# A change to a kernel

A Trainium2 kernel in raw Bass. Each change is traced through the code before it is run; then its result is given, and at the end why.

## The inputs

From the reference program:

~~~python
D_MODEL = 1024
BATCH = 1
SEQ = 512
DEPTH = 2
GRID_W = 64
CTX_LEN = 256
N_Q_HEADS = 8
N_KV_HEADS = 2
HEAD_DIM = 64
ATTN_WIDTH = N_Q_HEADS * HEAD_DIM
KV_WIDTH = N_KV_HEADS * HEAD_DIM
Q_BLOCK = 128
ROPE_THETA = 10000.0
POOL_WINDOWS = (2, 4, 8, 16)
N_POOL_GROUPS = 4
POOL_GROUP_DIM = 128
POOL_WIDTH = N_POOL_GROUPS * POOL_GROUP_DIM
MIX_IN_WIDTH = ATTN_WIDTH + 2 * KV_WIDTH + POOL_WIDTH
MIX_OUT_WIDTH = ATTN_WIDTH + POOL_WIDTH
CONV_WIDTH = D_MODEL
CONV_K = 3
N_EXPERTS = 16
EXPERT_FF = 1024
CAPACITY_FACTOR = 2
NORM_EPS = 1e-6
DEEPNORM_ALPHA = (2 * DEPTH) ** 0.25
DEEPNORM_BETA = (8 * DEPTH) ** -0.25
LRU_WIDTH = D_MODEL // 2
LRU_BLOCKS = 8
LRU_BLOCK = LRU_WIDTH // LRU_BLOCKS
CONV_WIDTH_2 = 4
LRU_C = 8.0
RET_HEADS = 8
RET_DIM = 64
RET_WIDTH = RET_HEADS * RET_DIM
RET_CHUNK = 128
RET_THETA = 10000.0
AB_IN = 2 * LRU_WIDTH + 4 * RET_WIDTH
AB_OUT = LRU_WIDTH + RET_WIDTH
NSA_HEADS = 16
NSA_KV_GROUPS = 4
NSA_HEAD_DIM = 64
CMP_LEN = 32
SLC_LEN = 64
def setup_inputs(seed=0):
    out = dict(first_inputs(seed))
    for name, value in second_inputs(seed + 1).items():
        if name != "x":
            out[name + "_2"] = value
    return out
def setup_inputs(seed=0):
    import zlib
    import numpy as np
    out = dict(_drawn_inputs(seed))
    spreads = {}
    factors = {'ctx': 8.0,
     'c_ctx': 3.017,
     'b_mod': 5.708,
     'q_norm_g': 8.0,
     'k_norm_g': 8.0,
     'pool_scale': 8.0,
     'attn_norm_2': 5.291,
     'gate_a_b_2': 8.0,
     'gate_x_b_2': 8.0,
     'cmp_pe_k_2': 64.0,
     'cmp_pe_v_2': 64.0,
     'ffn_norm_2': 5.931,
     'final_norm_2': 32.632}
    for name, (base, spread) in spreads.items():
        noise = np.random.default_rng([zlib.crc32(name.encode()), seed]).standard_normal(out[name].shape)
        drawn = base * np.exp(spread * noise) if base else spread * noise
        out[name] = __import__('jax').numpy.asarray(drawn.astype(out[name].dtype))
    for name, factor in factors.items():
        out[name] = (out[name] * factor).astype(out[name].dtype)
    return out
~~~

## The kernel

This version passes the check below. Parts that the changes do not touch are left out, as marked.

~~~python
from contextlib import ExitStack
from itertools import islice
import numpy as np
import concourse.bass as bass
from concourse import mybir
F32 = mybir.dt.float32
F32R = mybir.dt.float32r
ALU = mybir.AluOpType
ACT = mybir.ActivationFunctionType
AX = mybir.AxisListType.X
P = 128
D = 1024
S = 512
NT = S // P
NC = D // P
CTX = 256
# ... lines 17 to 37 left out
class Lane:
# ... lines 39 to 43 left out
    def wait_ge(self, sem, value):
        if value > self.seen.get(sem.name, 0):
            self.seen[sem.name] = value
            self.eng.wait_ge(sem, value)
# ... lines 48 to 63 left out
    def take(self, T, job, ring=(0, 8), n=1):
        lo, hi = ring
        at = -(-self.turn.get(ring, 0) // n) * n
        self.turn[ring] = at + n
        i = lo + at % (hi - lo)
        for b in range(i, i + n):
            if self.holder[b] is not None:
                freed = self.k.every("free", *self.holder[b])
                assert freed or self.k.counting, self.holder[b]
                for sem, value in freed:
                    T.wait_ge(sem, value)
            self.holder[b] = job
        self.place[job] = (i, n)
        return self.of(job)
    def of(self, job):
        i, n = self.place[job]
        return self.ap[:, i, :] if n == 1 else self.ap[:, i:i + n, :]
class Arena:
    def __init__(self, nc, offset, words):
        self.nc, self.offset, self.words, self.at, self.made = nc, offset, words, 0, 0
    def place(self, at, shape, dtype=F32):
# ... lines 85 to 102 left out
class Ring:
    def __init__(self, k, base, more):
        self.k, self.base, self.more, self.lent = k, base, more, []
# ... lines 106 to 125 left out
    def load(self, Y, key, src):
        self.load_parts(Y, key, src.shape[1], src.shape[2], [(slice(0, P), slice(0, src.shape[1]), src)])
    def load_parts(self, Y, key, chunks, cols, parts):
        assert chunks * cols <= SLOT
        i = self.slots.pop(0)
        self.slots.append(i)
        ap, sem = self.slot(i)
        if i in self.holder:
            Y.wait_ge(*self.k.at("weights used", self.holder[i]))
        self.holder[i] = key
        view = ap[:, 0:chunks * cols].rearrange("p (c n) -> p c n", c=chunks)
        self.count[i] = self.count.get(i, 0) + 16 * len(parts)
# ... lines 138 to 143 left out
class Units:
    def __init__(self, k, plan):
        self.k, self.plan = k, plan
        self.n0 = k.n_units
        k.n_units += len(plan)
        self.last_of = {key: i for i, (key, _, _) in enumerate(plan)}
    def __len__(self):
        return len(self.plan)
    def load(self, Y):
        got = set()
        for key, src, _ in self.plan:
# ... lines 155 to 157 left out
    def views(self, i):
        key, src, take = self.plan[i]
        view = take(self.k.ring.pieces[key])
        buf = self.k.unit_bufs[(self.n0 + i) % 2]
        c, n = view.shape[1], view.shape[2]
        return view, *(b[:, 0:c * n].rearrange("p (c n) -> p c n", c=c) for b in buf)
    def hi(self, A, i):
        view, hi, lo = self.views(i)
        A.wait_ge(*self.k.at("landed", self.plan[i][0]))
        A.wait_ge(*self.k.at("unit used", self.n0 + i - 2))
        act(A, hi, view, ACT.Copy, ("unit hi", self.n0 + i))
    def lo(self, V, i):
# ... lines 170 to 172 left out
        V.wait_ge(*self.k.at("unit hi", self.n0 + i))
        done = [("weights used", key)] if self.last_of[key] == i else []
        tt(V, lo, view, hi.bitcast(F32), ALU.subtract, ("unit split", self.n0 + i), *done)
    def ready(self, T, i):
        T.wait_ge(*self.k.at("unit split", self.n0 + i))
# ... lines 178 to 205 left out
def evac(lane, out, in_, *names):
    if lane.name == "act":
        act(lane, out, in_, ACT.Copy, *names)
    else:
        copy(lane, out, in_, *names)
def mm(T, out, lhsT, rhs, start, stop, *names):
    ins = T.eng.matmul(out, lhsT, rhs, start=start, stop=stop)
    if names:
        ins.then_inc(*T.mark(*names))
def mm3(T, out, lhsT, rhs, start, stop, *names):
    (lh, ll), (rh, rl) = lhsT, rhs
    mm(T, out, lh, rh, start, False)
    mm(T, out, lh, rl, False, False)
    mm(T, out, ll, rh, False, stop, *names)
# ... lines 220 to 259 left out
class Kernel:
# ... lines 261 to 268 left out
        self.T, self.V, self.A, self.G, self.Y = (
            Lane(self, n, self.sem(f"{n}_done")) for n in ("pe", "dve", "act", "pool", "sync"))
        self.psum = Psum(self, ctx.enter_context(nc.psum_tensor("psum", [P, 8, HALF], F32))[:, :, :])
# ... lines 272 to 281 left out
        self.arena = Arena(nc, nc.sbuf_base - 4 * words, low)
# ... lines 283 to 296 left out
    def note(self, name, sem, value):
        if self.counting:
            self.table.setdefault(name, []).append((sem, value))
        else:
            assert (sem, value) in self.table[name], name
    def at(self, *name):
        got = self.table.get(name)
        if got is None:
            assert self.counting or name[0] == "unit used" and name[1] < 0, name
            return self.T.sem, 0
        assert len(got) == 1, name
        return got[0]
    def every(self, *name):
        return self.table.get(name, [])
# ... lines 311 to 320 left out
def rows(w, c0, c1, n0, n1):
    return w[c0 * P:c1 * P, n0:n1].rearrange("(c p) n -> p c n", p=P)
def long_rows(w, i):
    return w[HALF * i:HALF * (i + 1), :].rearrange("(p c) n -> p c n", p=P)
def long_chunk(c):
    return slice(HALF * (c // 4) + c % 4, HALF * (c // 4 + 1), 4)
def column_units(name, w, n0, n1):
    plan = []
    for m0 in range(n0, n1, HALF):
        m1 = min(m0 + HALF, n1)
        for u0 in range(0, m1 - m0, 256):
            u1 = min(u0 + 256, m1 - m0)
            plan.append(((name, m0), rows(w, 0, NC, m0, m1), lambda v, u0=u0, u1=u1: v[:, :, u0:u1]))
    return plan
def chunk_units(name, w, c0, c1, n0, n1):
    plan = []
    for p0 in range(c0, c1, 8):
        p1 = min(p0 + 8, c1)
        for u0 in range(0, p1 - p0, 4):
            u1 = min(u0 + 4, p1 - p0)
            plan.append(((name, p0, n0), rows(w, p0, p1, n0, n1), lambda v, u0=u0, u1=u1: v[:, u0:u1, :]))
# ... lines 342 to 346 left out
def feature_bank(k, T, units, i, j, x, job, last, ring=(0, 8), chunk=None):
    hi, lo = units.ready(T, i)
    s = slice(j * P, (j + 1) * P)
    bank = k.psum.take(T, job, ring)
    for c in range(NC):
# ... lines 352 to 354 left out
        if c == NC - 1 and last:
            names.append(("unit used", units.n0 + i))
        mm3(T, bank[:, 0:S], (hi[:, c, s], lo[:, c, s]), (x[0][:, c, :], x[1][:, c, :]), c == 0, c == NC - 1, *names)
def feature_pe(k, T, units, x, job, chunk=None):
    at = 0
# ... lines 360 to 364 left out
def token_pe(k, T, units, tiles, job, width, total, ring=(0, 8), between=None):
    banks = []
    c0 = 0
    for i in range(len(units)):
        hi, lo = units.ready(T, i)
        n = hi.shape[1]
        for t, x in enumerate(tiles):
            if i == 0:
                banks.append(k.psum.take(T, job(t), ring))
            for c in range(c0, c0 + n):
                names = []
                if c == c0 + n - 1 and t == len(tiles) - 1:
                    names.append(("unit used", units.n0 + i))
                if c == total - 1:
                    names.append(("full", *job(t)))
# ... lines 380 to 383 left out
def tile_parts(x, t):
    s = slice(t * P, (t + 1) * P)
# ... lines 386 to 402 left out
class Modulation(Nothing):
    HALVES = 6 * D // HALF
    SCALES = (2, 3, 8, 9)
    def __init__(self, k, layer, m, ring):
        self.k, self.layer, self.m, self.ring = k, layer, m, ring
        self.key = ("mod", layer)
        self.steps = self.HALVES
# ... lines 410 to 417 left out
    def products(self, T, j, ring=None):
# ... lines 419 to 422 left out
        bank = k.psum.take(T, (*self.key, j), ring or self.ring)
        for r in range(2):
            for g in range(4):
                c = 4 * r + g
                names = [("full", *self.key, j), ("weights used", (*self.key, j))] if c == 7 else []
                mm(T, bank[32 * g:32 * g + 32, :], m["cond"][:, c, :], w[:, c, :], r == 0, r == 1, *names)
    def part(self, j):
        return self.m["part"][:, j % 2, :]
    def sums(self, T, i, ring=None):
# ... lines 432 to 434 left out
        bank = k.psum.take(T, (*self.key, "sum", i), ring or self.ring)
        for n in range(4):
            names = [("full", *self.key, "sum", i)] if n == 3 else []
            s = slice(n, HALF, 4) if 6 <= i < 10 else slice(n * P, (n + 1) * P)
            tr(T, k, bank[:, n * P:(n + 1) * P], self.part(i)[:, s], *names)
    def part_out(self, lane, j, before=None):
# ... lines 441 to 444 left out
        evac(lane, self.part(j), k.psum.of((*self.key, j)), ("free", *self.key, j))
# ... lines 446 to 452 left out
        bank = k.psum.of((*self.key, "sum", i)).rearrange("p (n g r) -> p n r g", n=4, g=4)
# ... lines 454 to 456 left out
    def step_sync(self, Y, j):
        if j < self.steps:
            self.load_half(Y, j)
    def step_pe(self, T, j):
        if j < self.steps:
            self.products(T, j)
        if 0 < j <= self.steps:
            self.sums(T, j - 1)
    def step_act(self, A, j):
        if j < self.steps:
            self.part_out(A, j, j - 2 if j > 1 else None)
    def step_dve(self, V, j):
        if j == 0:
            self.bias_dve(V)
        if 0 < j <= self.steps:
            self.sum_out(V, j - 1)
class RoutedModulation(Modulation):
    BANKS = (3, 8)
    def __init__(self, k, layer, m, ring):
        super().__init__(k, layer, m, ring)
        self.steps = self.HALVES - 3
    def rest_sync(self, Y):
        self.load_half(Y, self.steps)
        self.k.ring.widen(Y, AttnInputs.KEY)
        for j in range(self.steps + 1, self.HALVES):
            self.load_half(Y, j)
    def first_pe(self, T):
        self.products(T, self.steps, (0, 7))
    def rest_pe(self, T):
        a, b, c = range(self.steps, self.HALVES)
# ... lines 487 to 491 left out
    def rest_act(self, A):
        for j in range(self.steps, self.HALVES):
            self.part_out(A, j, j - 2)
        A.wait_ge(*self.k.at("full", *self.key, "sum", self.HALVES - 1))
    def rest_dve(self, V):
        for j in range(self.steps, self.HALVES):
            self.sum_out(V, j)
class FirstModulation(Modulation):
# ... lines 500 to 518 left out
    def rest_act(self, A, j):
        self.part_out(A, j, {4: 0, 5: 1}.get(j, j - 2))
def inverse_root_a(V, out, in_, scale, *names):
    ts(V, out, in_, scale, EPS, ALU.mult, ALU.add, *names)
def spread_pe(k, T, key, diag, ring=(0, 7)):
    for half in range(2):
        T.wait_ge(*k.at("diag", key))
        T.wait_ge(*k.at("ones"))
        bank = k.psum.take(T, (key, "spread", half), ring)
        for i in range(4):
            names = [("full", key, "spread", half)] if i == 3 else []
            mm(T, bank[:, i * P:(i + 1) * P], k.ones, diag[:, 4 * half + i, :], True, True, *names)
class PostNorm(Nothing):
# ... lines 532 to 536 left out
        self.row, self.diag = k.arena(D), k.arena(NC, P)
# ... lines 538 to 547 left out
    def spread(self, lane, half):
        k = self.k
        lane.wait_ge(*k.at("full", self.key, "spread", half))
        evac(lane, self.row[:, half * HALF:(half + 1) * HALF], k.psum.of((self.key, "spread", half)),
# ... lines 552 to 554 left out
        job = (self.key, "out", t, half)
# ... lines 556 to 616 left out
        job = (self.key, "out", t, half)
        V.wait_ge(*self.k.at("full", *job))
        return self.k.psum.of(job)
    def norms_dve(self, V, after=None):
# ... lines 621 to 640 left out
def project_out_tile(k, T, key, xT, t, ring=(0, 7)):
    for half in range(2):
        T.wait_ge(*k.at("landed", (key, half)))
        w = k.ring.pieces[(key, half)]
        job = (key, "out", t, half)
        bank = k.psum.take(T, job, ring)
        for c in range(NC):
            names = [("full", *job)] if c == NC - 1 else []
            if c == NC - 1 and t == NT - 1:
                names.append(("weights used", (key, half)))
            mm(T, bank, xT[:, c, t * P:(t + 1) * P], w[:, c, :], c == 0, c == NC - 1, *names)
class MixerOut(Nothing):
    def __init__(self, k, key, before, m, w, xT, gain, bias, layer, heads=False, rest=None):
        self.k, self.key, self.before, self.w, self.xT, self.heads = k, key, before, w, xT, heads
# ... lines 655 to 657 left out
    def sync(self, Y):
# ... lines 659 to 662 left out
        for half in range(2):
            n = slice(half * HALF, (half + 1) * HALF)
            self.k.ring.load_parts(Y, (self.key, half), NC, HALF,
                                   [(slice(64 * i, 64 * i + 64), slice(0, 4), own[i, :, :, n]) for i in range(2)]
                                   + [(slice(0, P), slice(4, NC), self.w[HALF:D, n].rearrange("(c p) n -> p c n", p=P))])
# ... lines 668 to 743 left out
class AttnInputs(Nothing):
    KEY = "attn in"
    KV, FILL, TURN, Q = (0, 3), (2, 4), (0, 2), (4, 8)
    NK = (CTX + S) // P
    PAD = 16
    def __init__(self, k, m, first, cat):
        self.k, self.m, self.first = k, m, first
        self.qT, self.kT, self.v = k.arena(4, S), k.arena(CTX + S), k.arena(self.NK, P)
# ... lines 752 to 755 left out
        self.kn, self.st = k.arena(self.NK, P), k.arena(48)
# ... lines 757 to 779 left out
    def pool(self, G):
        k, d, m = self.k, self.k.dram, self.m
        self.first.pool(G)
        for i in range(2):
            if i:
                G.wait_ge(*k.at("landed", ("mod", 0, 2)))
            n = slice(i * HALF, (i + 1) * HALF)
# ... lines 787 to 797 left out
    def inputs(self, half):
        for c in range(4 * half, 4 * half + 4):
            for i, (x, parts) in enumerate(((self.m["catT"], self.uT), (self.m["raw_ctx"], self.ucT))):
# ... lines 801 to 804 left out
    def pe(self, T):
        k, f = self.k, self.first
        f.pair_pe(T, 0)
        run = k.psum.take(T, ("kv", "in"), self.KV, 3).rearrange("p b (t n) -> p (b t) n", t=2)
        for i in range(2):
# ... lines 810 to 812 left out
            for c in range(4 * i, 4 * i + 4):
                T.wait_ge(*k.at("u", c, 0))
                T.wait_ge(*k.at("u", c, 1))
                for n in range(self.NK):
                    names = []
                    if c % 4 == 3 and n == self.NK - 1:
                        names.append(("unit used", self.kv_units.n0 + i))
                        if i:
                            names.append(("full", "kv", "in"))
                    mm3(T, run[:, n, :], self.kv_tile(n, c), (hi[:, c % 4, :], lo[:, c % 4, :]), c == 0 and n % 2 == 0, c == NC - 1 and n % 2 == 1, *names)
        banks = [k.psum.take(T, ("q", "in", h), self.Q, 2) for h in range(2)]
        for i in range(2):
            hi, lo = self.q_units.ready(T, i)
            for t in range(NT):
                for c in range(4 * i, 4 * i + 4):
                    names = []
                    if c % 4 == 3 and t == NT - 1:
                        names.append(("unit used", self.q_units.n0 + i))
                    if c == NC - 1 and t % 2:
                        names.append(("full", "q", "in", t // 2))
                    s = slice(t * P, (t + 1) * P)
# ... lines 834 to 837 left out
        for i, (n0, n1) in enumerate(((0, 4), (4, self.NK))):
            bank = k.psum.take(T, ("k", "turned", i), self.TURN)
            for n in range(n0, n1):
                tr(T, k, bank[:, (n - n0) * P:(n - n0 + 1) * P], self.kn[:, n, :], *([("full", "k", "turned", i)] if n == n1 - 1 else []))
# ... lines 842 to 853 left out
    def act(self, A):
# ... lines 855 to 864 left out
        run = k.psum.of(("kv", "in")).rearrange("p b (t n) -> p (b t) n", t=2)
        A.wait_ge(*k.at("full", "kv", "in"))
        act(A, self.square[:, 0:self.NK * P].rearrange("p (t n) -> p t n", n=P), run[:, :, 0:P], ACT.Square, ("squared", "k"))
        act(A, self.v, run[:, :, P:2 * P], ACT.Copy, ("free", "kv", "in"))
# ... lines 869 to 880 left out
        for i, (n0, n1) in enumerate(((0, 4), (4, self.NK))):
            A.wait_ge(*k.at("full", "k", "turned", i))
            act(A, self.kT[:, n0 * P:n1 * P], k.psum.of(("k", "turned", i))[:, 0:(n1 - n0) * P], ACT.Copy, ("free", "k", "turned", i))
# ... lines 884 to 888 left out
        for t in range(NT):
            A.wait_ge(*k.at("full", "q", "turned", t))
            act(A, self.qT[:, :, t * P:(t + 1) * P], k.psum.of(("q", "turned", t)).rearrange("p (g q) -> p g q", g=4),
# ... lines 892 to 896 left out
        at = 0 if what == "k" else 16 + 16 * what[1]
# ... lines 898 to 902 left out
    def dve(self, V):
# ... lines 904 to 919 left out
        run = k.psum.of(("kv", "in")).rearrange("p b (t n) -> p (b t) n", t=2)
        V.wait_ge(*k.at("squared", "k"))
        st = self.stat("k", 12)
        reduce(V, st, self.square[:, 0:self.NK * P].rearrange("p (h d) -> p h d", d=DH), ALU.add)
# ... lines 924 to 926 left out
        st = st.rearrange("p (t h) -> p t h", h=2).unsqueeze(3).to_broadcast([P, self.NK, 2, DH])
        tt(V, self.kn.rearrange("p t (h d) -> p t h d", h=2), run[:, :, 0:P].rearrange("p t (h d) -> p t h d", h=2), st, ALU.mult,
# ... lines 929 to 931 left out
        tt(V, kn, kn, self.gk.unsqueeze(1).to_broadcast([P, 2 * self.NK, DH]), ALU.mult)
        self.turn(V, self.kn[:, 2:self.NK, :], 0, NT, 2, ("rotated", "k"))
# ... lines 934 to 954 left out
            f.sum_out(V, 5 + h)
        for j in range(7, 12):
            f.sum_out(V, j)
        V.end(self.KEY)
    def input_lo(self, V, c, i, x, hi, lo):
        V.wait_ge(*self.k.at("u hi", c, i))
        tt(V, lo, x, hi.bitcast(F32), ALU.subtract, ("u", c, i))
    def turn(self, V, x, t0, tiles, heads, *names):
        x = x.rearrange("p t (h d two) -> p t h d two", h=heads, two=2)
        n = tiles * heads * 32
        a, b = [self.half[:, i, 0:n].rearrange("p (t h d) -> p t h d", t=tiles, d=32) for i in range(2)]
        c, s = [y[:, t0:t0 + tiles, :].unsqueeze(2).to_broadcast([P, tiles, heads, 32]) for y in (self.cos, self.sin)]
        x0, x1 = x[:, :, :, :, 0], x[:, :, :, :, 1]
# ... lines 968 to 981 stand in the diff
        self.grp = k.arena(4, P)
        assert k.arena.at <= inputs.heads_end + 2 * NC * S + 2 * NC * CTX
        self.steps = [(g, t) for g in range(4) for t in range(NT)]
    def sync(self, Y):
        for j in range(self.filler.steps):
            self.filler.step_sync(Y, j)
    def pool(self, G):
        k, x, PAD = self.k, self.x, self.x.PAD
        k.fence(G, AttnInputs.KEY)
        k.loads(G, "groups", [(self.grp, k.dram["w_pool_grp"].rearrange("g c d -> c g d")), (self.p_scale, k.dram["pool_scale_cols"])])
        self.filler.pool(G)
        G.wait_ge(*k.at("loaded", "x"))
# ... lines 994 to 1002 left out
            means, own = x.dbl[:, (g + 1) % 2, 0:S], x.pad[:, g, PAD:PAD + S]
            tt(G, means, src[:, PAD - w2:PAD - w2 + S], x.inv[:, g, :], ALU.mult)
            tt(G, own, means, own, ALU.subtract, ("pooled", g))
        G.end(self.KEY)
    def last_of_group(self, n):
        return n >= 0 and self.steps[n][1] == NT - 1
    def pool_step(self, n):
        return (n - 6) // 2 if n in (6, 8, 10, 12) else None
    def pe(self, T):
        k = self.k
        k.fence(T, AttnInputs.KEY)
        last = len(self.steps)
# ... lines 1015 to 1025 stand in the diff
                T.wait_ge(*k.at("loaded", "groups"))
                bank = k.psum.take(T, ("p out", g), self.TURNED)
                mm(T, bank, self.grp[:, g, :], self.x.pad[:, g, self.x.PAD:self.x.PAD + S], True, True, ("full", "p out", g))
        T.end(self.KEY)
# ... lines 1030 to 1043 stand in the diff
        for k0 in range(0, self.NK, 4):
            if i and k0:
                break
            job = ("pt", n, i, k0)
            bank = k.psum.take(T, job, self.TURNED)
            blocks = [(i, k0 + j) for j in range(4)] if k0 == 0 else [(h, k0 + j) for h in range(2) for j in range(2)]
            for j, (h, kt) in enumerate(blocks):
                tr(T, k, bank[:, j * P:(j + 1) * P], self.prob[:, n % self.BUFS, h, kt * P:(kt + 1) * P],
                   *([("full", *job)] if j == 3 else []))
    def turned(self, lane, n, i, k0):
        k = self.k
# ... lines 1055 to 1077 stand in the diff
        last = len(self.steps)
        for n in range(last + 3):
            if 2 <= n < last + 2:
                self.turned(A, n - 2, 0, 0)
            if n < last:
                b = n % self.BUFS
                A.wait_ge(*k.at("max", n))
                if n >= self.BUFS:
                    A.wait_ge(*k.at("full", "pt", n - self.BUFS, 1, 0))
                for i in range(2):
                    act(A, self.prob[:, b, i, :], self.score_view(n)[:, i, :], ACT.Exp,
                        *([("exp", n), ("free", "scores", n)] if i else []),
                        bias=self.neg[:, b, i:i + 1], scale=1.0, accum_out=self.sum[:, b, i:i + 1])
            if self.last_of_group(n - 3):
                g = self.steps[n - 3][0]
                A.wait_ge(*k.at("full", "values", g))
                act(A, self.m["catT"][:, g, :], k.psum.of(("values", g)), ACT.Copy, ("free", "values", g))
# ... lines 1095 to 1102 left out
    def dve(self, V):
        k = self.k
        k.fence(V, AttnInputs.KEY)
        last = len(self.steps)
        for n in range(last + 2):
            if n < last:
                V.wait_ge(*k.at("full", "scores", n))
# ... lines 1110 to 1118 left out
    def normalise(self, V, n):
# ... lines 1120 to 1123 left out
        tt(V, pr, pr, sm.unsqueeze(2).to_broadcast([P, 2, self.N]), ALU.mult, ("normal", n))
# ... lines 1125 to 1128 left out
        job = (key, "turn", c)
        bank = k.psum.take(T, job)
# ... lines 1131 to 1135 left out
        self.k, self.m, self.experts, self.before = k, m, experts, experts.end_key
# ... lines 1137 to 1139 left out
        k.arena.at = experts.work_at
# ... lines 1141 to 1149 left out
        k.arena.at = top
# ... lines 1151 to 1243 left out
class Experts(Nothing):
# ... lines 1245 to 1249 left out
    def __init__(self, k, layer, m, before, rest=None):
        self.k, self.layer, self.before, self.rest = k, layer, before, rest
# ... lines 1252 to 1255 left out
        place, at = k.arena.place, k.arena.at
# ... lines 1257 to 1282 left out
        self.row = place(work + 4 * D, (D,))
        assert self.cols_at + 4 * NC <= k.arena.words
        self.norm = SumNorm(k, self.end_key, self, "ln_ffn_g", "ln_ffn_b", layer)
        self.after = self.source = None
# ... lines 1287 to 1329 left out
    def logits_pe(self, T, t):
# ... lines 1331 to 1334 left out
        bank = k.psum.of((key, "logits"))
        for q in range(2):
            T.wait_ge(*k.at("free", key, "turn", t, q))
        for c in range(NC):
            mm(T, bank[:, t * E:(t + 1) * E], self.uT[:, t % 2, c, :], self.router[:, c, :], c == 0, c == NC - 1,
# ... lines 1340 to 1344 left out
        job = (key, "turn", t, q)
# ... lines 1346 to 1373 left out
    def sync(self, Y):
# ... lines 1375 to 1378 left out
        for what, e in self.order():
            given = {("down", 0): MORE_SLOTS + 1, ("down", 1): MORE_SLOTS, ("down", 4): MORE_SLOTS - 1}.get((what, e))
            if given:
                k.ring.drop(len(k.ring.base) + given)
            for name in {"up": ("w_exp_gate", "w_exp_up"), "down": ("w_exp_down",)}.get(what, ()):
# ... lines 1384 to 1389 left out
        bank = k.psum.take(T, (key, "affT"), self.ROUTING)
# ... lines 1391 to 1396 left out
        bank = k.psum.take(T, (key, "rank"), self.ROUTING)
# ... lines 1398 to 1408 left out
    def act(self, A):
# ... lines 1410 to 1424 left out
        for what, e in self.order():
            {"slots": self.slots_act, "up": self.up_act, "flip": self.flip_act, "rows": self.rows_act, "turned": self.turned_act}.get(what, self.nothing)(A, e)
        self.down_act(A, E - 1)
        after = self.after
# ... lines 1429 to 1446 left out
    def dve(self, V):
# ... lines 1448 to 1461 left out
        for _ in range(CAP // 8):
# ... lines 1463 to 1484 left out
        for what, e in self.order():
            {"slots": self.slots_dve, "up": self.up_dve, "down": self.down_dve, "gates": self.gates_dve, "rows": self.rows_dve, "turned": self.turned_dve,
             "gather": self.gather_dve, "back": self.back_dve}.get(what, self.nothing)(V, e)
        after = self.after
# ... lines 1489 to 1515 left out
    def rows_pe(self, T, p):
        k, key = self.k, self.key
        own = slice(p * P, (p + 1) * P)
        for half in range(2):
            job = (key, "rows", p, half)
            bank = k.psum.take(T, job, (0, 8) if p else self.ROUTING)
            for t in range(NT):
# ... lines 1523 to 1525 left out
                for i, part in enumerate(self.h_parts):
                    end = t == NT - 1 and i == 1
                    mm(T, bank, self.onehot[0][:, t, own], part[:, t, half * HALF:(half + 1) * HALF], t == 0 and i == 0, end,
# ... lines 1529 to 1538 left out
    def rows_out(self, lane, p, half):
        job = (self.key, "rows", p, half)
# ... lines 1541 to 1543 left out
        evac(lane, self.y[:, half * HALF:(half + 1) * HALF], self.k.psum.of(job), ("free", *job))
# ... lines 1545 to 1550 left out
        job = (self.key, "pair", p, 0)
# ... lines 1552 to 1557 left out
        job = (self.key, "pair", p, 1)
# ... lines 1559 to 1565 left out
        job = (self.key, "gather", c)
# ... lines 1567 to 1569 left out
    def gather_pe(self, T, c):
        k = self.k
        job = (self.key, "gather", c)
        bank = k.psum.take(T, job)
        for t in range(NT):
            T.wait_ge(*k.at(self.key, "onehot", 1, t, 0))
            for i, part in enumerate(self.h_parts):
                end = t == NT - 1 and i == 1
                mm(T, bank, part[:, t, long_chunk(c)], self.onehot[1][:, t, :], t == 0 and i == 0, end,
                   *([("full", *job)] if end else []))
    def gates_pe(self, T, g):
        k, key = self.k, self.key
        bank = k.psum.take(T, (key, "gates", g))
        for pr in range(4):
            pair = 4 * g + pr
            for t in range(NT):
                T.wait_ge(*k.at(key, "onehot", g, t, 0 if g or pr == 0 else 2))
                mm(T, bank[:, 2 * pr:2 * pr + 2], self.onehot[g][:, t, pr * P:(pr + 1) * P].bitcast(F32),
# ... lines 1588 to 1602 left out
    def slots_out(self, lane, t, g):
        k = self.k
        job = (self.key, "slots", t, g)
        lane.wait_ge(*k.at("full", *job))
        evac(lane, self.slotsT[:, 4 * g:4 * g + 4, t * P:(t + 1) * P], k.psum.of(job).rearrange("p (a b) -> p a b", a=4),
# ... lines 1608 to 1612 left out
    def up_pe(self, T, e):
# ... lines 1614 to 1618 left out
        for w in ("w_exp_gate", "w_exp_up"):
            bank = k.psum.take(T, (key, w, e))
            for c in range(NC):
# ... lines 1622 to 1624 left out
                for half in range(2):
                    names = []
                    if half and c % 4 == 3:
                        names.append(("weights used", piece))
                    if half and c == NC - 1:
                        names.append(("full", key, w, e))
                    mm(T, bank[64 * half:64 * half + 64, :], x, k.ring.pieces[piece][:, c % 4, half * HALF:(half + 1) * HALF],
# ... lines 1632 to 1649 left out
        bank = k.psum.take(T, (key, "hid", e))
# ... lines 1651 to 1653 left out
    def down_pe(self, T, e):
        k, key, b = self.k, self.key, e % 2
        T.wait_ge(*k.at("free", key, "hid", e))
        bank = k.psum.take(T, (key, "down", e))
        for c in range(NC):
# ... lines 1659 to 1661 left out
            for half in range(2):
                names = []
                if half and c % 4 == 3:
                    names.append(("weights used", piece))
                if half and c == NC - 1:
                    names.append(("full", key, "down", e))
                mm(T, bank[64 * half:64 * half + 64, :], x, k.ring.pieces[piece][:, c % 4, half * HALF:(half + 1) * HALF],
                   c == 0, c == NC - 1, *names)
    def y_parts(self, e):
        q, pair = slice(64 * (e % 2), 64 * (e % 2) + 64), e // 2
# ... lines 1672 to 1682 left out
    def down_act(self, A, e):
        k, key = self.k, self.key
        hi, lo, y, gate = self.y_parts(e)
        if e == E - 1:
            for half in range(2):
                s = slice(4 * half, 4 * half + 4)
# ... lines 1689 to 1693 left out
    def down_dve(self, V, e):
        k, key = self.k, self.key
        q = slice(64 * (e % 2), 64 * (e % 2) + 64)
        V.wait_ge(*k.at("full", key, "down", e))
        for half in range(2):
            V.wait_ge(*k.at("free", self.end_key, "spread", half))
            rows_, cols = slice(64 * half, 64 * half + 64), slice(half * HALF, (half + 1) * HALF)
# ... lines 1701 to 1703 left out
        if e == E - 1:
            for half in range(2):
                s = slice(4 * half, 4 * half + 4)
# ... lines 1707 to 1711 left out
    def back_pe(self, T, job):
# ... lines 1713 to 1722 left out
        bank = k.psum.of(name) if last else k.psum.take(T, name)
        for pair in range(p0, p1):
            s = self.slotsT[:, pair, t * P:(t + 1) * P]
            end = pair == p1 - 1
            mm(T, bank, s, self.high[:, pair, 4 * half:4 * half + 4, :], pair == p0 and not last, False)
            mm(T, bank, s, self.low_of(pair)[:, half * HALF:(half + 1) * HALF], False, end, *([("full", *name)] if end else []))
    def plus_pe(self, T, job):
# ... lines 1730 to 1732 left out
        bank = k.psum.take(T, (self.end_key, "out", t, half))
        mm(T, bank, k.ident, k.h[:, t, half * HALF:(half + 1) * HALF], True, False)
# ... lines 1735 to 1746 left out
class Normed:
    def __init__(self, k, key, gain_cols, dst, before, units, scratch, ring=(0, 8)):
        self.k, self.key, self.dst, self.before, self.units, self.ring = k, key, dst, before, units, ring
        self.junk, self.diag = k.arena.place(scratch, (D,)), k.arena.place(scratch + D, (NT, P))
        self.r, self.gain = k.small(NT), k.small(NC)
        k.norm_gains.append((self.gain, gain_cols))
# ... lines 1753 to 1769 left out
    def turned(self, T, out, t, c, *names):
        mm(T, out, self.k.h[:, t, c * P:(c + 1) * P], self.diag[:, t, :], True, True, *names)
# ... lines 1772 to 1808 left out
    def lo(self, V, t):
        k = self.k
        V.wait_ge(*k.at("loaded", "norm_gains"))
        for c in range(NC):
            job, s = (self.key, "turn", t, c // 4), slice(t * P, (t + 1) * P)
            V.wait_ge(*k.at(self.key, "hi", t, c // 4 * 4 + 3))
            names = [("free", *job)] if c % 4 == 3 else []
            if t == NT - 1:
                names.append((self.key, "x", c))
# ... lines 1818 to 1858 left out
class ResidualOut(Nothing):
    def __init__(self, k, key, before, w, xT, pairs=False):
        self.k, self.key, self.before, self.w, self.xT, self.pairs = k, key, before, w, xT, pairs
        self.after = None
    def sync(self, Y):
# ... lines 1864 to 1867 left out
        for half in range(2):
            self.k.ring.load_parts(Y, (self.key, half), NC, HALF,
                                   [(slice(64 * p, 64 * p + 64), slice(4 * a, 4 * a + 4), w[a, p, :, :, half * HALF:(half + 1) * HALF])
# ... lines 1871 to 1897 left out
class SplitOut(ResidualOut):
    def __init__(self, k, key, before, w, xT):
        super().__init__(k, key, before, w, xT, pairs=True)
# ... lines 1901 to 1903 left out
    def chunks(self, i):
        return (self.key, i // 4), slice(2 * (i % 4), 2 * (i % 4) + 2)
# ... lines 1906 to 1921 left out
    def whole_tile(self, T):
        k, job = self.k, (self.key, "out", 0, 0)
        T.wait_ge(*k.at("landed", (self.key, 0)))
        w = k.ring.pieces[(self.key, 0)]
        bank = k.psum.take(T, job, (0, 4))
        for c in range(NC):
            mm(T, bank, self.xT[:, c, 0:P], w[:, c, :], c == 0, c == NC - 1, (self.key, "whole", c), *([("full", *job)] if c == NC - 1 else []))
    def tile(self, T, t, half):
        k, job = self.k, (self.key, "out", t, half)
        low = k.ring.low_pieces[(self.key, half)]
        bank = k.psum.take(T, job, (0, 4))
# ... lines 1933 to 1950 left out
        job = (self.key, "out", t, half)
# ... lines 1952 to 1990 left out
        self.k, self.key, self.before, self.after = k, f"ffn{layer}", before, None
# ... lines 1992 to 2006 left out
        for _, _, up, down in self.groups:
            yield from ((u, i) for u in (up, *down) for i in range(len(u)))
    def sync(self, Y):
        for _, _, up, down in self.groups:
# ... lines 2011 to 2034 left out
        before = None
# ... lines 2036 to 2071 left out
        before = None
# ... lines 2073 to 2090 left out
        job = (self.key, "out", f0, half, t)
# ... lines 2092 to 2117 left out
class Recurrent(Nothing):
    KEY = "ab_out"
    QKVG = ("q", "k", "v", "g")
    LOW, HIGH = (0, 4), (4, 8)
    FILL, O, TURNED = (0, 2), (2, 3), (3, 4)
# ... lines 2123 to 2129 left out
        self.before, self.after = before, None
        at = k.arena.at
# ... lines 2132 to 2142 left out
        at = x_at + 4 * packed
# ... lines 2144 to 2146 left out
        self.qT, self.kT = k.arena(4, S), k.arena(4, S)
# ... lines 2148 to 2161 left out
        for name, n0 in (("q", 1024), ("k", 1536), ("v", 2048), ("g", 2560)):
# ... lines 2163 to 2221 left out
    def scores_pe(self, T, p, kt):
        k = self.k
        n = S - kt * P
        run = k.psum.take(T, ("ret s", p, kt), self.HIGH, 2)
# ... lines 2226 to 2235 left out
        bank = k.psum.take(T, ("ret o", p), self.O)
# ... lines 2237 to 2247 left out
        bank = k.psum.take(T, ("ret turned", p), self.TURNED)
# ... lines 2249 to 2255 left out
        job = (self.KEY, part, t, half)
        bank = k.psum.take(T, job, self.HIGH if part else self.FILL)
# ... lines 2258 to 2272 left out
    def weights_hi(self, A, part, half):
# ... lines 2274 to 2276 left out
        A.wait_ge(*k.at("unit used", u.n0 + part))
# ... lines 2278 to 2521 left out
    def decayed(self, V, p, kt0):
        k = self.k
        decay = k.ring.pieces["decay"]
        for kt in (kt0, kt0 + 1):
            n = S - kt * P
            at = sum(S - j * P for j in range(kt))
            V.wait_ge(*k.at("full", "ret s", p, kt))
# ... lines 2529 to 2558 left out
        job = (self.KEY, part, t, half)
# ... lines 2560 to 2573 left out
        self.qT = k.arena(NC, S)
        self.ksT, self.kwT = k.arena(2, S), k.arena(2, S)
        at = k.arena.at
# ... lines 2577 to 2598 left out
        k.arena.at = self.top
# ... lines 2600 to 2620 left out
        return next((job for job, i in self.turn.items() if i == n), None)
# ... lines 2622 to 2640 left out
        bank = k.psum.take(T, ("nsa g turned",))
# ... lines 2642 to 2646 left out
        bank = k.psum.take(T, ("nsa", "g"))
# ... lines 2648 to 2655 left out
        token_pe(self.k, T, self.units[name], [tile_parts(self.x, t) for t in range(NT)], lambda t: ("nsa", name, t), HALF, NC)
# ... lines 2657 to 2669 left out
        bank = k.psum.take(T, ("cmp up", i))
# ... lines 2671 to 2691 left out
        bank = k.psum.take(T, ("cmp turned",))
# ... lines 2693 to 2811 left out
class SparseAttention(Nothing):
    KEY = "nsa"
    SCORES, TURNED, VALUES = (0, 4), (4, 7), (7, 8)
# ... lines 2815 to 2817 left out
        k.arena.at = inputs.keep
        self.prob = k.arena(self.BUFS, 2 * S)
        self.neg, self.sum = k.arena(self.BUFS, 16), k.arena(self.BUFS, 16)
        self.PT = k.arena(self.BUFS, 2, S)
# ... lines 2822 to 2830 left out
        k.arena.at = inputs.top
# ... lines 2832 to 2835 left out
    def first(self, n):
        t, a, branch, r, _ = self.units[n]
# ... lines 2838 to 2841 left out
    def scores_view(self, n):
        t, a, branch, r, heads = self.units[n]
        run = self.k.psum.of(("nsa s", n))
# ... lines 2845 to 2867 left out
    def scores(self, T, n):
# ... lines 2869 to 2909 left out
    def values(self, T, n):
        k = self.k
        t, a, branch, r, heads = self.units[n]
        if branch == 0:
            return
        if self.first(n):
            c = self.cmp_unit(t)
            T.wait_ge(*k.at("free", "nsa pt", c, 0))
            bank = k.psum.take(T, ("nsa o", t, a), self.VALUES)
            for h in range(4):
                for p in range(2):
                    g = 2 * a + p
                    mm(T, bank[64 * p:64 * p + 64, h * P:(h + 1) * P], self.x.vc[:, h, g * DH:(g + 1) * DH],
                       self.PTc[:, t % 2, (2 * p + a) * P:(2 * p + a + 1) * P], h == 0, False,
                       *([("nsa cmp used", t, a)] if h == 3 and p else []))
        bank = k.psum.of(("nsa o", t, a))
        for p in range(2):
            T.wait_ge(*k.at("free", "nsa pt", n, p))
        w = heads * P
        for kt in range(t + 1):
            for p in range(2):
                names = []
                if kt == t and p:
                    names.append(("nsa used", n))
                    if self.last(n):
                        names.append(("full", "nsa o", t, a))
                mm(T, bank[64 * p:64 * p + 64, r * P:r * P + w], self.vals[branch][:, kt, (2 * a + p) * DH:(2 * a + p + 1) * DH],
                   self.PT[:, n % self.BUFS, p, kt * w:(kt + 1) * w], False, kt == t and self.last(n), *names)
    def turned(self, lane, n, p):
# ... lines 2939 to 2941 left out
        bank = k.psum.of(("nsa pt", n, p))
        if branch == 0:
            if t >= 2:
                lane.wait_ge(*k.at("nsa cmp used", t - 2, 1))
            evac(lane, self.PTc[:, t % 2, :], bank, ("free", "nsa pt", n, p))
            return
        before = n - self.BUFS
        if before >= 0 and self.units[before][2] == 0:
            before -= 1
        if before >= 0:
            lane.wait_ge(*k.at("nsa used", before))
# ... lines 2953 to 3054 left out
        self.k, self.before, self.out = k, before, out
# ... lines 3056 to 3085 left out
def plan(k, out):
# ... lines 3087 to 3093 left out
    k.arena.at = k.arena.words // 8 * 8 - 2 * HALF - 48 - NC * 32 - 2 * NC
# ... lines 3095 to 3099 left out
    k.arena.at = after_cat
# ... lines 3101 to 3105 left out
    k.arena.at = top
# ... lines 3107 to 3109 left out
        k.arena.at = base
# ... lines 3111 to 3119 left out
    k.arena.at = base
    recurrent = Recurrent(k, "scatter1")
    last = base + NC * S
    k.arena.at = last
# ... lines 3124 to 3126 left out
    k.arena.at = base
# ... lines 3128 to 3132 left out
    q_at, n0 = last + 2 * NC * S, second_ffn.norm.units.n0
# ... lines 3134 to 3210 left out
~~~

## The check

Each version is built for the chip and then run in the instruction-level simulator with its race detector on. The run must end, and the outputs must be finite and agree with the reference within bounds. A version can fail by a data race, a semaphore race, a deadlock, NaN or inf, wrong values, a read of memory that it has not written, or a refusal by the build. The simulator fills memory that was never written with NaN and refuses most reads of bytes that still belong to an earlier tile.

## Change 1, to the kernel above

~~~diff
--- before.py
+++ after.py
@@ -968,14 +968,14 @@
         rotation(V, x0, x1, x0, x1, c, s, a, b, *names)
 class Attention(Nothing):
     KEY = "attention"
-    SCORES, TURNED = (0, 4), (4, 8)
+    SCORES, VALUES, TURNED = (0, 3), (3, 4), (4, 8)
     BUFS = 3
     def __init__(self, k, m, inputs, filler):
         self.k, self.m, self.x, self.filler = k, m, inputs, filler
         self.N = CTX + S
         self.NK = self.N // P
         k.arena.at = inputs.heads_end
-        self.PT = k.arena(2, self.NK, S)
+        self.PT = [k.arena(2, self.NK, P) for _ in range(2)]
         self.prob = k.arena(self.BUFS, 2, self.N)
         self.neg, self.sum = k.arena(self.BUFS, 2), k.arena(self.BUFS, 2)
         self.p_scale = k.arena(4)
@@ -1015,11 +1015,11 @@
         for n in range(last + 3):
             if n < last:
                 self.scores(T, n)
-            if self.last_of_group(n - 3):
-                self.values(T, n - 3)
             if 2 <= n < last + 2:
                 for i in range(2):
                     self.transposes(T, n - 2, i)
+            if n >= 3:
+                self.values(T, n - 3)
             self.filler.step_pe(T, n)
             if (g := self.pool_step(n)) is not None:
                 T.wait_ge(*k.at("pooled", g))
@@ -1030,14 +1030,13 @@
     def scores(self, T, n):
         k = self.k
         g, t = self.steps[n]
-        run = k.psum.take(T, ("scores", n), self.SCORES, 4)
-        for b, (n0, n1) in enumerate(((0, 512), (512, self.N))):
-            for i in range(2):
-                q = slice(64 * i, 64 * i + 64)
-                mm(T, run[:, 2 * i + b, 0:n1 - n0], self.x.qT[q, g, t * P:(t + 1) * P], self.x.kT[q, n0:n1], True, True,
-                   *([("full", "scores", n)] if b and i else []))
+        run = k.psum.take(T, ("scores", n), self.SCORES, 3)
+        for i, bank, at, n0, n1 in ((0, 0, 0, 0, 512), (1, 2, 0, 256, self.N), (0, 1, 0, 512, self.N), (1, 1, 256, 0, 256)):
+            q = slice(64 * i, 64 * i + 64)
+            mm(T, run[:, bank, at:at + n1 - n0], self.x.qT[q, g, t * P:(t + 1) * P], self.x.kT[q, n0:n1], True, True,
+               *([("full", "scores", n)] if at else []))
     def score_view(self, n):
-        return self.k.psum.of(("scores", n)).rearrange("p (i b) n -> p i (b n)", i=2)[:, :, 0:self.N]
+        return self.k.psum.of(("scores", n)).rearrange("p b n -> p (b n)").rearrange("p (i n) -> p i n", i=2)
     def transposes(self, T, n, i):
         k = self.k
         T.wait_ge(*k.at("normal", n))
@@ -1055,23 +1054,30 @@
         g, t = self.steps[n]
         job = ("pt", n, i, k0)
         lane.wait_ge(*k.at("full", *job))
-        if g:
-            lane.wait_ge(*k.at("full", "values", g - 1))
-        s = slice(t * P, (t + 1) * P)
+        if n >= 2:
+            lane.wait_ge(*k.at("turned used", n - 2))
+        PT = self.PT[n % 2]
         if k0 == 0:
-            evac(lane, self.PT[:, i, 0:4, s], k.psum.of(job).rearrange("p (a b) -> p a b", a=4), ("free", *job))
+            evac(lane, PT[:, i, 0:4, :], k.psum.of(job).rearrange("p (a b) -> p a b", a=4), ("free", *job))
         else:
-            evac(lane, self.PT[:, :, 4:6, s], k.psum.of(job).rearrange("p (h a b) -> p h a b", h=2, a=2), ("free", *job))
+            evac(lane, PT[:, :, 4:6, :], k.psum.of(job).rearrange("p (h a b) -> p h a b", h=2, a=2), ("free", *job))
     def values(self, T, n):
         k = self.k
-        g = self.steps[n][0]
+        g, t = self.steps[n]
         for job in ((n, 0, 0), (n, 0, 4), (n, 1, 0)):
             T.wait_ge(*k.at("free", "pt", *job))
-        bank = k.psum.take(T, ("values", g), self.TURNED)
+        if t == 0:
+            k.psum.take(T, ("values", g), self.VALUES)
+        bank = k.psum.of(("values", g))
         for kt in range(self.NK):
             for i in range(2):
-                mm(T, bank[64 * i:64 * i + 64, :], self.x.v[:, kt, 64 * i:64 * i + 64], self.PT[:, i, kt, :],
-                   kt == 0, kt == self.NK - 1, *([("full", "values", g)] if kt == self.NK - 1 and i else []))
+                names = []
+                if kt == self.NK - 1 and i:
+                    names.append(("turned used", n))
+                    if t == NT - 1:
+                        names.append(("full", "values", g))
+                mm(T, bank[64 * i:64 * i + 64, t * P:(t + 1) * P], self.x.v[:, kt, 64 * i:64 * i + 64], self.PT[n % 2][:, i, kt, :],
+                   t == 0 and kt == 0, t == NT - 1 and kt == self.NK - 1, *names)
     def act(self, A):
         k = self.k
         k.fence(A, AttnInputs.KEY)
~~~

### Trace

1. The hunks in order.
- Constants: `SCORES` shrinks from four banks (0..3) to three (0..2), bank 3 becomes `VALUES`, and `TURNED` stays 4..7. `PT` changes from one [2, 6, 512] tile to a list of two [2, 6, 128] tiles.
- `pe`: `values` moves after the transposes and runs at every n >= 3, no longer once a group.
- `scores` and `score_view`: two heads of 768 columns are packed into 1536 flat columns of three banks. The matmul order becomes a list of four tuples.
- `turned`: the wait on `("full", "values", g - 1)` becomes one on `("turned used", n - 2)`, and the target becomes `PT[n % 2]`.
- `values`: there is one call per step, writing 128 columns of the bank that the group shares. New marks are `("turned used", n)`, and `("full", "values", g)` at t == 3.

2. Space. The old `PT` had 2*6*512 = 6144 words a partition. The new pair has 2 * (2*6*128) = 3072. Later allocations in this constructor move down, and the printed assert `k.arena.at <= inputs.heads_end + ...` only gets easier. Space is not at issue.

3. Is the score layout right? Head 0 keys 0..511 go to bank 0 columns 0..511, flat 0..511. Tuple `(0, 1, 0, 512, self.N)` puts keys 512..767 in bank 1 at 0..255, flat 512..767. Tuple `(1, 1, 256, 0, 256)` puts head 1 keys 0..255 in bank 1 at 256..511, flat 768..1023. Tuple `(1, 2, 0, 256, self.N)` puts keys 256..767 in bank 2, flat 1024..1535. `score_view` splits flat 1536 as i=2, n=768, so each head is contiguous and in key order. Each matmul stays inside one bank and all columns are written.

4. Does the second start=True in bank 1 harm the first? It clears written bits, not data, and no matmul accumulates in either half afterwards. The values survive that.

5. The mark `if at` is true only for the last tuple, at = 256. The Trainium skill's TensorE page states that matmuls complete in program order, so `("full", "scores", n)` on the fourth covers all four. One entry per n satisfies `assert len(got) == 1`.

6. Can the four score matmuls meet in a bank? `q = slice(64 * i, 64 * i + 64)` selects contraction rows 0..63 for head 0 and 64..127 for head 1, in both `qT[q, ...]` and `kT[q, ...]`. These are two different row tiles. All outputs cover 128 partitions, hence all four quadrants.
For n = 0 the queue holds: row tile 0 to bank 0, row tile 64 to bank 2, row tile 0 to bank 1 (256 columns), row tile 64 to bank 1 (256 columns). The removed code wrote bank `2 * i + b`, so head 0 had banks 0 and 1 and head 1 had banks 2 and 3, with no bank shared.
The third and fourth matmuls now share bank 1 and every quadrant, at different columns. The TensorE page says that matmuls on different row groups run concurrently, starting about 4 ns apart. The PSUM page says that different row tiles may not access the same bank at the same time, that software must separate them, and that two TensorE writes from different row tiles of one tiling mode into one bank and quadrant raise a collision at four or more columns.

7. Does anything separate the third and fourth? `mm` issues `T.eng.matmul` with no wait, and only the fourth carries an increment. The only waits in `scores` come from `take`, before the first. Disjoint columns do not help, because the rule goes by bank and quadrant. In-order completion does not stop the overlap while both stream. The suspicion stands, and it recurs at every n from 0 to 15.

8. Bank reuse between steps. `take` with n=3 rounds the turn to a multiple of 3, and `lo + at % 3` is 0, so banks 0..2 are taken each time. At n = 1 the holder is `("scores", 0)` and T waits for `("free", "scores", 0)`, marked by the second Exp. No write overtakes that read.

9. Values accumulation. For g = 0, t = 0, kt = 0 the two column tiles start with True, on partitions 0..63 and 64..127, so each clears its own quadrants in bank 3. At t = 1, kt = 0, start is False and columns 128..255 have clear bits, so that write overwrites; kt = 1..5 then add. t = 2 and 3 follow in the same way. No second start occurs within the group. The two halves are column tiles on disjoint partitions with full 128-row contraction, which the PSUM page allows together. The sum is sound.

10. Is bank 3 handed over in order? At PE loop n = 7, `values(4)` takes the bank for group 1 and waits for `("free", "values", 0)`. ACT marks that in its loop n = 6 after `("full", "values", 0)`, which PE issues at its own loop 6 (`values(3)`). That order has no cycle. Whether the filler's ring touches bank 3 is in left-out lines.

11. `PT` reuse. `turned` at step 2 waits for `("turned used", 0)`, marked by the last matmul of `values(0)` at PE loop 3. Step 15 waits for 13, marked at PE loop 16. Before reading, `values` waits for free of jobs (n,0,0), (n,0,4) and (n,1,0), which fill `[:, 0, 0:4]`, `[:, :, 4:6]` and `[:, 1, 0:4]`: all twelve blocks. Neither unwritten reads nor overwrites remain there.

12. Deadlock. ACT's `turned(n - 2)` at loop n needs `turned used` n - 4, made at PE loop n - 1, ahead of the transposes of loop n. PE `values(n - 3)` needs evacuations of transposes issued at loop n - 1, which in turn need values at loop n - 2. At n = 18 `values(15)` runs, closing group 3 with `("full", "values", 3)`. The DVE calls to `turned` are left out; the wait they inherit lies further back than their own transposes. The printed lines contain no cycle.

13. Weighing. Layout, accumulation, `PT` reuse and hand-over of bank 3 hold on the printed lines. The fault met first is in the first `scores` call: consecutive matmuls from row tiles 0 and 64 write bank 1 in all quadrants with nothing between them, in every step. The forecast is a PSUM bank conflict between two TensorE writes. The residual doubt is whether the detector models row-tile overlap; if it does not, the printed lines give no other failure.

Verdict before the run: it fails with a data race (chance of passing: 16 in 100).

### Result

The version failed with a data race.

~~~text
PsumBankConflict: PSUM bank conflict (core 0): PE WRITE(psum) and the earlier PE WRITE(psum) both use PSUM bank 1, partitions 0-31, and nothing orders them: the earlier instruction is PE instruction #505 and engine PE is only synchronized with PE instructions through #502. PSUM collision: two Tensor Engine matmuls from different row tiles (stationary operands at SBUF partitions 0 and 64, tiling mode 64x128) write the same PSUM bank quadrant (partitions 0-127 and 0-127) without ordering. The PE array runs different row tiles of one tiling mode concurrently; on trn2 this is NRT error 1004 (PSUM_COLLISION) at 4 or more fp32 columns per matmul and silently wrong sums at 1-2 columns.
Prior Instruction I-1461 :  PE Matmult out=[dt.float32@psum_set+512:[[4096, 128], [1, 256]]] in=[dt.float32@scratch16_67_set+512:[[768, 64], [1, 256]], dt.float32@scratch15_66_set:[[2048, 64], [1, 128]]] start_tensor_calc=True stop_tensor_calc=True tile_size=(64, 128) tile_position=(0, 0) 
Current Instruction I-1462 :  PE Matmult out=[dt.float32@psum_set+768:[[4096, 128], [1, 256]]] in=[dt.float32@scratch16_67_set+49152:[[768, 64], [1, 256]], dt.float32@scratch15_66_set+131072:[[2048, 64], [1, 128]]] start_tensor_calc=True stop_tensor_calc=True tile_size=(64, 128) tile_position=(64, 0)  update:S[pe_done]++1
~~~

## Trying a fix

Steps 6 and 7 found it: I-1461 is the tuple `(0, 1, 0, 512, self.N)` and I-1462 `(1, 1, 256, 0, 256)`, row tiles 0 and 64 in bank 1. A repair must order them; waiting for the third's completion keeps the three-bank packing.

~~~diff
--- before.py
+++ after.py
@@ -1034,6 +1034,11 @@
         for i, bank, at, n0, n1 in ((0, 0, 0, 0, 512), (1, 2, 0, 256, self.N), (0, 1, 0, 512, self.N), (1, 1, 256, 0, 256)):
             q = slice(64 * i, 64 * i + 64)
-            mm(T, run[:, bank, at:at + n1 - n0], self.x.qT[q, g, t * P:(t + 1) * P], self.x.kT[q, n0:n1], True, True,
-               *([("full", "scores", n)] if at else []))
+            names = []
+            if at:
+                T.wait_ge(*k.at("scores shared", n))
+                names.append(("full", "scores", n))
+            elif bank == 1:
+                names.append(("scores shared", n))
+            mm(T, run[:, bank, at:at + n1 - n0], self.x.qT[q, g, t * P:(t + 1) * P], self.x.kT[q, n0:n1], True, True, *names)
     def score_view(self, n):
         return self.k.psum.of(("scores", n)).rearrange("p b n -> p (b n)").rearrange("p (i n) -> p i n", i=2)
~~~

The third matmul marks `("scores shared", n)` on its own completion, and PE waits for it before the fourth, so bank 1 has one writer at a time. The wait counts only increments already issued, so it can neither deadlock nor meet an uncounted increment before it. The next step is held by `("free", "scores", n)`. The new mark adds one to PE's count, which the table recounts. Left-out filler lines touching bank 3 remain the main risk, and a modest one. Chance of passing: 86 in 100.

The patched version passed the check.

The run confirms that the wait between the third and fourth score matmuls removes the conflict, and that no second fault shows in the simulator; the patched version was not run on a chip. It cures the fault and keeps the three-bank packing. It gives up the overlap of those two matmuls. The forecast's risk about bank 3 rested on left-out filler lines, and nothing failed there. The try says that a repair must order the two matmuls; that holds only while they share bank 1. Giving each head banks of its own, as the removed lines did, would also remove the conflict, at the price of the fourth bank.

## Why change 1 failed

The deciding rule stands in the Trainium skill's PSUM page: two TensorE writes from different row tiles of one tiling mode may not meet in one bank and quadrant, and disjoint columns do not help. Before the change the bank index `2 * i + b` gave each head two banks of its own. By that page a chip would be harmed too: 256 columns is above the four at which error 1004 was measured. This kernel on a chip: not run.

The trace in hindsight. The cause was reached as well as the outcome. Step 6 decided it by pairing the row tiles with the shared bank, and step 7 closed it by finding no wait between the two matmuls. Step 10 left the filler's banks to unseen lines, and step 12 the DVE calls to `turned`. The patched version keeps both and changes only `scores`, so neither failed in the simulator. The doubt in step 13, whether the detector models row-tile overlap, is settled: it does. The run of the patched version showed no second fault.

To carry over. When matmul outputs are packed into fewer PSUM banks, list for each bank the row tiles (start partitions of the operands) that write it; two different row tiles of one tiling mode in one bank and quadrant need a wait for the first write's completion or an explicit drain between them, even at disjoint columns.
